# A change to a kernel

A Trainium2 kernel in raw Bass. Each change is traced through the code before it is run; then its result is given, and at the end why.

## The inputs

From the reference program:

~~~python
D_MODEL = 2048
BATCH = 1
SEQ = 512
DEPTH = 1
CHUNK = 64
Q_BLOCK = 128
ROPE_THETA = 10000.0
EPS = 1e-6
MIX_WIDTH = D_MODEL
HEAD_DIM = 128
A_WIDTH = MIX_WIDTH // 2
B_WIDTH = MIX_WIDTH - A_WIDTH
A_HEADS = A_WIDTH // HEAD_DIM
B_HEADS = B_WIDTH // HEAD_DIM
IDX_HEADS = 16
IDX_DIM = 64
TOPK_MAX = 256
SPLITS = (A_WIDTH, A_WIDTH, A_WIDTH, A_WIDTH, IDX_HEADS * IDX_DIM, IDX_DIM, IDX_HEADS,
          B_WIDTH, B_WIDTH, B_WIDTH, B_WIDTH)
N_IN = sum(SPLITS)
DEPTH_2 = 2
SB_HEADS = 8
SB_HEAD_DIM = 128
SB_WIDTH = SB_HEADS * SB_HEAD_DIM
POOL_WINDOWS = (2, 4, 8, 16)
POOL_GROUPS = len(POOL_WINDOWS)
POOL_WIDTH = D_MODEL - SB_WIDTH
POOL_GROUP_DIM = POOL_WIDTH // POOL_GROUPS
MIX_WIDTH_2 = SB_WIDTH + POOL_WIDTH
EVEN_IN = 4 * SB_WIDTH + 2 * POOL_WIDTH
BLOCK_Q = 128
RWKV_HEAD_DIM = 64
RWKV_HEADS = D_MODEL // RWKV_HEAD_DIM
DECAY_LORA = 96
ICLR_LORA = 96
GN_EPS = 64e-5
L2_EPS = 1e-12
LN_EPS = 1e-5
DEEPNORM_ALPHA = (2 * DEPTH_2) ** 0.25
def setup_inputs(seed=0):
    out = dict(first_inputs(seed))
    for name, value in second_inputs(seed + 1).items():
        if name != "x":
            out[name + "_2"] = value
    return out
def setup_inputs(seed=0):
    import zlib
    import numpy as np
    out = dict(_drawn_inputs(seed))
    spreads = {}
    factors = {'ada_b': 4.129,
     'norm_g': 8.0,
     'q_norm_g': 8.0,
     'k_norm_g': 8.0,
     'idx_k_norm_g': 8.0,
     'hgrn_lb_logits': 8.0,
     'hgrn_norm_g': 8.0,
     'ev_pool_scale_2': 4.14,
     'od_w1_2': 8.0,
     'od_w2_2': 8.0,
     'od_a0_2': 8.0,
     'od_k_k_2': 36.091,
     'od_k_a_2': 6.318,
     'od_gn_w_2': 6.85,
     'od_gn_b_2': 25.707}
    for name, (base, spread) in spreads.items():
        noise = np.random.default_rng([zlib.crc32(name.encode()), seed]).standard_normal(out[name].shape)
        drawn = base * np.exp(spread * noise) if base else spread * noise
        out[name] = jnp.asarray(drawn.astype(out[name].dtype))
    for name, factor in factors.items():
        out[name] = (out[name] * factor).astype(out[name].dtype)
    return out
~~~

## The kernel

This version passes the check below. Parts that the changes do not touch are left out, as marked.

~~~python
import math
from contextlib import ExitStack
import numpy as np
import concourse.bass as bass
from concourse import mybir
F32 = mybir.dt.float32
F32R = mybir.dt.float32r
I32 = mybir.dt.int32
ACT = mybir.ActivationFunctionType
ALU = mybir.AluOpType
AX = mybir.AxisListType
P = 128
SEQ = 512
# ... lines 14 to 19 stand in the diff
HEADS = 8
HD = 128
IDX_HEADS, IDX_DIM, N_SEL = 16, 64, 128
CH = 64
# ... lines 24 to 29 left out
IDX_SCALE = IDX_DIM ** -0.5
# ... lines 31 to 34 left out
G_KW = 0
G_QI = 1
G_ATT = G_QI + 2
G_HG = G_ATT + HEADS
G_OUT1 = G_HG + HEADS
G_EVA = G_OUT1 + 4
# ... lines 41 to 47 stand in the diff
_at = 0
for _name, _n in (("c", 16), ("ada_b", 48), ("norm_g", 16), ("qg", 1), ("kg", 1), ("ikg", 1), ("lb0", 8),
                  ("lb1", 8), ("hg", 1), ("pscale", 8), ("mu", 96), ("w0", 16), ("a0", 16), ("k_k", 16),
                  ("k_a", 16), ("r_k", 16), ("gn_w", 16), ("gn_b", 16), ("ln_g", 32), ("ln_b", 32), ("freq", 2)):
    COLS[_name] = _at
    _at += _n
NCOLS = _at
# ... lines 55 to 67 left out
COL_O = [sum(COL_W[:b]) for b in range(TB)]
CAUSAL = sum(ROW_W)
def wait(eng, sem, value):
    if not isinstance(value, int) or value > 0:
# ... lines 72 to 78 stand in the diff
            return ctx.enter_context(nc.sbuf_tensor(name, shape, dt))
        def sem(name):
            return ctx.enter_context(nc.semaphore(name))
        x1_d = nc.dram_tensor("x1_scratch", (KT, P, SEQ), F32).ap()
        rkvg_d = nc.dram_tensor("rkvg_scratch", (4, KT, P, SEQ), F32).ap()
        at = (nc.sbuf_base + 31) // 32 * 32
        WS = sb("WS", [P, (2 * KT + 4 * SKT) * SEQ])
# ... lines 86 to 90 left out
        WH = [placed(f"WH{r}", [P, SKT, GC], (2 * KT + SKT * r) * SEQ) for r in range(2)]
        WL = [placed(f"WL{r}", [P, SKT, GC], (2 * KT + SKT * (2 + r)) * SEQ) for r in range(2)]
        X = sb("X", [P, KT * SEQ])
        RAW = [sb(f"RAW{r}", [P, SKT * GC]) for r in range(2)]
        NWK = 18
        WK = sb("WK", [P, NWK * SEQ])
        TBL = sb("TBL", [P, CAUSAL + 4 * SEQ])
        COL = sb("COL", [P, NCOLS])
        MOD = sb("MOD", [P, 48])
# ... lines 100 to 105 left out
        OMU = sb("OMU", [P, 6 * KT])
        PJ = ctx.enter_context(nc.psum_tensor("PJ", [P, 4, SEQ], F32))
        AB = ctx.enter_context(nc.psum_tensor("AB", [P, 4, SEQ], F32))
# ... lines 109 to 111 left out
        def col(name, i=0):
            return COL[:, bass.ds(COLS[name] + i, 1)]
        def wk(i, n=1):
            return WK[:, i * SEQ:(i + n) * SEQ]
# ... lines 116 to 123 left out
        consts_in = sem("consts_in")
        x_in = sem("x_in")
        ada_in = [sem(f"ada_in{r}") for r in range(4)]
        cols_in = sem("cols_in")
        ada_used = sem("ada_used")
        ada_added = sem("ada_added")
        ones_set = sem("ones_set")
        row_sum = sem("row_sum")
# ... lines 132 to 138 stand in the diff
        x_sd = sem("x_sd")
        raw_in = [sem(f"raw_in{r}") for r in range(2)]
        wh_ready = sem("wh_ready")
        wl_ready = sem("wl_ready")
        slot_done = sem("slot_done")
        evac_a = sem("evac_a")
        evac_d = sem("evac_d")
        src_ready = sem("src_ready")
        xh_ready = sem("xh_ready")
        xl_ready = sem("xl_ready")
        table_in = sem("table_in")
        band_in = sem("band_in")
        S = {}
        def s(name):
            if name not in S:
                S[name] = sem(name)
            return S[name]
# ... lines 156 to 163 left out
        def ada_pe(pe, cg, b, squares=False):
            wait(pe, row_out, cg - 1)
            for k in range(SLOTS):
                pe.wait_ge(ada_in[k], 16 * cg + 16)
                for j in range(ADA_PE):
                    at = (k * SKT + j) * SEQ
# ... lines 170 to 187 left out
        def ada_act(act, cg, b):
            act.wait_ge(row_sum, cg + 1)
            wait(act, row_used, cg - 1)
            nc.scalar.activation(ada_row(b), AB[0:1, 2 + b, :], ACT.Copy).then_inc(row_out, 1)
        def ada_dve(dve, cg, b):
            wait(dve, row_sum, cg - 1)
            for k in range(SLOTS):
# ... lines 195 to 197 left out
                w, c = WK[:, (SKT * k + ADA_PE) * SEQ:SKT * (k + 1) * SEQ], SILU[:, SKT * k + ADA_PE:SKT * (k + 1)]
                if k == 0:
                    nc.vector.tensor_scalar(ada_sum(b), w, c, None, ALU.mult).then_inc(ada_added, 1)
# ... lines 201 to 207 stand in the diff
                wait(pe, xl_ready, KT * refill + SKT * (k + 1))
            wait(pe, wl_ready, g + 1)
# ... lines 210 to 249 stand in the diff
            evac()
            if steps is not None:
# ... lines 252 to 266 stand in the diff
            evac()
            if steps is not None:
# ... lines 269 to 275 stand in the diff
            for kt in tiles:
                wait(act, src_ready, KT * e + kt + 1)
                if kt % SKT == 0:
                    wait(act, slot_done, SLOTS * (G - 1) + kt // SKT + 1)
                nc.scalar.activation(tile(XH, kt), src(kt), ACT.Copy).then_inc(xh_ready, 1)
        def dve_refill(dve, e, src, tiles=range(KT)):
            for kt in tiles:
                wait(dve, xh_ready, KT * e + kt + 1)
                nc.vector.tensor_tensor(tile(XL, kt), src(kt), tile(XH, kt).bitcast(F32),
                                        ALU.subtract).then_inc(xl_ready, 1)
        def evac_act_plain(n0, n1, scale0=1.0):
            def f():
                if scale0 != 1.0:
                    nc.scalar.activation(wk(0), PJ[:, 0, :], ACT.Copy, scale=scale0)
                    nc.scalar.activation(wk(1), PJ[:, 1, :], ACT.Copy).then_inc(evac_a, 1)
                else:
                    nc.scalar.activation(WK[:, n0 * SEQ:n1 * SEQ].rearrange("p (b n) -> p b n", n=SEQ),
                                         PJ[:, n0:n1, :], ACT.Copy).then_inc(evac_a, 1)
            return f
        def evac_dve_plain(n0, n1):
            def f():
                nc.vector.tensor_copy(WK[:, n0 * SEQ:n1 * SEQ].rearrange("p (b n) -> p b n", n=SEQ),
                                      PJ[:, n0:n1, :]).then_inc(evac_d, 1)
            return f
# ... lines 300 to 418 left out
        def kw_act_pre(act):
            nc.scalar.drain()
            nc.scalar.activation(wk(4), wk(0), ACT.Square).then_inc(ix("sq"), 1)
# ... lines 422 to 436 left out
        def qi_pe(pe, u, k):
# ... lines 438 to 445 left out
            elif k == 1:
                wait(pe, ix("roped"), u + 1)
                n = 0
                for hh in range(8):
                    lo = (hh % 2) * IDX_DIM
# ... lines 451 to 458 left out
        def qi_act(act, u, k):
            if k == 1:
                for n in range(32):
# ... lines 462 to 464 left out
                    nc.scalar.activation(wk(13 + n % 2)[:, 0:ROW_W[b]], AB[:, n % 4, 0:ROW_W[b]], ACT.Relu,
                                         scale=IDX_SCALE).then_inc(ix("relu"), 1)
# ... lines 467 to 667 left out
        def out_act(act, g, n, gate, bank):
            def f():
                wait(act, s("res_added"), g)
                for j in (2, 3):
                    scale = MOD[:, bass.ds(32 + n + j, 1)] if gate else 1.0
                    m = nc.scalar.activation(wk(14 + j), bank[:, j, :], ACT.Copy, scale=scale)
                m.then_inc(evac_a, 1)
            return f
        def out_dve(dve, g, n, kind, bank, G):
            def f():
                if kind != 3:
                    wait(dve, s("res_in"), 16 * g + 16)
                for j in range(4):
                    if j == 2:
                        wait(dve, evac_a, G + 1)
                    y = bank[:, j, :] if j < 2 else wk(14 + j)
                    x = tile(X, n + j)
                    if kind == 1:
                        if j < 2:
                            m = nc.vector.scalar_tensor_tensor(x, y, MOD[:, bass.ds(32 + n + j, 1)], wk(j), ALU.mult,
                                                               ALU.add)
                        else:
                            m = nc.vector.tensor_tensor(x, y, wk(j), ALU.add)
                    else:
                        m = nc.vector.scalar_tensor_tensor(x, x if kind == 3 else wk(j), ALPHA, y, ALU.mult, ALU.add)
                    if j == 1:
                        m.then_inc(evac_d, 1)
                if kind == 1:
                    dve.drain().then_inc(s("res_added"), 1)
                else:
                    dve.drain().then_inc(s("res_added"), 1)
                    for j in range(4):
                        nc.vector.tensor_tensor(SUM, SUM, tile(X, n + j), ALU.add)
                        dve.drain()
            return f
# ... lines 703 to 788 left out
        def sb_dve(dve, h, k):
# ... lines 790 to 792 left out
            elif k == 1:
                z, a, sp = (WK[:, i * SEQ:i * SEQ + CAUSAL] for i in (4, 7, 10))
# ... lines 795 to 827 left out
        def pool_act_pre(act, g, G):
            wait(act, evac_d, G + 1)
            wait(act, s("mix_done"), PBASE + g)
            nc.scalar.activation(wk(14, 2), wk(2, 2), ACT.Silu).then_inc(pk("gs"), 1)
        def pool_pe(pe, g, k):
            if k == 0:
                wait(pe, evac_a, G_POOL + 1 + g)
# ... lines 835 to 849 left out
            elif k == 2:
                wait(pe, pk("copied"), g + 1)
                wait(pe, pk("w_in"), 16 * g + 16)
# ... lines 853 to 856 left out
                m.then_inc(pk("mixed"), 1)
        def pool_act(act, g, k):
            if k == 0:
                wait(act, pk("u_t"), g + 1)
                nc.scalar.activation(wk(4), AB[:, 0, :], ACT.Copy).then_inc(pk("u_a"), 1)
            elif k == 1:
                wait(act, pk("pooled"), g + 1)
                nc.scalar.activation(blocks4(wk(6, 2)), AB[:, 2:4, :], ACT.Copy).then_inc(pk("copied"), 1)
        blocks4 = lambda a: a.rearrange("p (b n) -> p b n", n=SEQ)
        def pool_dve(dve, g, k):
# ... lines 867 to 869 left out
            elif k == 2:
                wait(dve, pk("mixed"), g + 1)
# ... lines 872 to 876 left out
        s("mix_scaled")
        ZERO = SC[:, 5:6]
        def mix_act(act, e, k, G):
# ... lines 880 to 897 stand in the diff
                nc.scalar.activation(blocks4(wk(0, 2)), bank[:, 0:2, :], ACT.Copy).then_inc(evac_a, 1)
            return f
        def rw_dve(dve, n, bank):
            def f():
                wait(dve, s("rk_stored"), 16 * n)
                nc.vector.tensor_copy(blocks4(wk(2, 2)), bank[:, 2:4, :]).then_inc(evac_d, 1)
            return f
        def ws(i, n=1):
            buf, first = ((WS, 0) if i < 48 else (RAW[0], 48) if i < 52 else (RAW[1], 52) if i < 56 else
# ... lines 907 to 912 left out
        bank = lambda i: PJ[:, i, :] if i < 4 else AB[:, i - 4, :]
# ... lines 914 to 1021 left out
        def products(b, lhs, rhs, done, width=P):
# ... lines 1023 to 1184 left out
        def wv_dve(dve, p, more):
# ... lines 1186 to 1209 left out
            for c in range(1, NCH - 1):
                dve.wait_ge(wv("hop"), 6 * p + c)
                STT(wc(T_S, c + 1), bank(c % 2)[:, 0:P], DEC[:, c:c + 1], wc(T_GG, c), ALU.mult,
                    ALU.add).then_inc(wv("st"), 1)
# ... lines 1214 to 1218 left out
            V(ws(T_O), ws(T_O), bank(2), ALU.subtract).then_inc(wv("oc"), 1)
# ... lines 1220 to 1226 left out
            V(tile(WK, p), ws(T_O), ws(T_GS), ALU.mult).then_inc(wv("done"), 1)
# ... lines 1228 to 1234 left out
        def _(sp):
            sp.dma_start(COL[:, :], cols_d).then_inc(cols_in, 16)
            for k in range(SLOTS):
                sp.dma_start(WK[:, k * 4 * SEQ:(k + 1) * 4 * SEQ], ada_d[0, k]).then_inc(ada_in[k], 16)
            sp.dma_start(MAT[:, :], mats_d).then_inc(consts_in, 16)
            sp.dma_start(CI[:, :], causal_i_d).then_inc(consts_in, 16)
            sp.dma_start(MASK.bitcast(I32)[:, 0:SEQ], positions).then_inc(consts_in, 16)
            for q in range(4):
                sp.dma_start(X[:, q * 4 * SEQ:(q + 1) * 4 * SEQ].rearrange("p (k n) -> p k n", n=SEQ),
                             xT.rearrange("(k p) n -> p k n", p=P)[:, q * 4:(q + 1) * 4, :]).then_inc(x_in, 16)
            with sp.Fori(1, ADA_GROUPS) as cg:
                for k in range(SLOTS):
                    sp.wait_ge(ada_used, SLOTS * (cg - 1) + (k + 1))
                    sp.wait_ge(ada_added, SLOTS * (cg - 1) + (k + 1))
# ... lines 1249 to 1264 stand in the diff
            wv_load(sp, 0)
            wv_load_lora(sp, 0)
            with sp.Fori(0, PAIRS - 1) as p:
                sp.wait_ge(wv("lora"), p + 1)
                wv_load_lora(sp, p + 1)
                sp.wait_ge(wv("free"), p + 1)
# ... lines 1271 to 1277 stand in the diff
            sp.wait_ge(s("out_stored"), 16 * KT)
        @block.gpsimd
        def _(pool):
            pool.wait_ge(ix("roped"), 2)
            pool.dma_start(RESET, rows_d[:, 0:SEQ]).then_inc(table_in, 16)
            pool.wait_ge(s("mix_done"), HEADS)
            pool.dma_start(BAND, band_d).then_inc(band_in, 16)
            pool.wait_ge(s("mix_done"), 2 * HEADS)
            for g in range(4):
                wait(pool, s("res_added"), g)
                src = xT.rearrange("(k p) n -> p k n", p=P)
                pool.dma_start(blocks4(wk(0, 4)), src[:, 4 * g:4 * g + 4, :]).then_inc(s("res_in"), 16)
                pool.wait_ge(s("res_added"), g + 1)
                pool.dma_start(x1_d[4 * g:4 * g + 4].rearrange("k p n -> p k n"),
                               blocks4(X[:, 4 * g * SEQ:4 * (g + 1) * SEQ])).then_inc(s("res_stored"), 16)
            for g in range(4):
                pool.wait_ge(s("mix_done"), PBASE if g == 0 else PBASE + g)
                pool.dma_start(WP, wpool_d[g]).then_inc(pk("w_in"), 16)
# ... lines 1296 to 1301 left out
            for n in range(16):
                m, g = n // 4, n % 4
                pool.wait_ge(evac_a, G_RW + n + 1)
                pool.wait_ge(evac_d, G_RW + n + 1)
                pool.dma_start(rkvg_d[m, 4 * g:4 * g + 4].rearrange("k p n -> p k n"),
                               blocks4(wk(0, 4))).then_inc(s("rk_stored"), 16)
            pool.wait_ge(s("rk_stored"), 256)
            pool.wait_ge(wl_ready, SLOTS * G_OUT3)
            pool.wait_ge(slot_done, SLOTS * G_OUT3)
            pool.dma_start(RSET, rows_d[:, 0:SEQ]).then_inc(s("reset_in"), 16)
# ... lines 1312 to 1316 left out
        def _(pe):
# ... lines 1318 to 1336 left out
            def pe_out(G0, refill, steps=None):
                pe_group(pe, G0, refill=refill, bank=PJ, ago=1, steps=steps)
                pe_group(pe, G0 + 1, bank=AB, ago=1)
                with pe.Fori(1, 2) as i:
                    pe_group(pe, G0 + 2 * i, bank=PJ, ago=1)
                    pe_group(pe, G0 + 2 * i + 1, bank=AB, ago=1)
# ... lines 1343 to 1349 left out
            pe_group(pe, G_POOL, steps=lambda k: sb_pe(pe, HEADS - 1, k))
            with pe.Fori(1, 4) as g:
                pe_group(pe, G_POOL + g, steps=lambda k: pool_pe(pe, g - 1, k))
            for k in range(5):
# ... lines 1354 to 1364 stand in the diff
                pe_inputs(pe, 0, i)
            for i in range(9):
                pe_matrices(pe, 0, i)
# ... lines 1368 to 1374 stand in the diff
            act.wait_ge(cols_in, 16)
            nc.scalar.activation(SILU, COL[:, COLS["c"]:COLS["c"] + KT], ACT.Silu).then_inc(silu_c, 1)
            ada_act(act, 0, 0)
            for kt in range(KT):
# ... lines 1379 to 1381 left out
                nc.scalar.activation(wk(16 + kt % 2), tile(X, kt), ACT.Square).then_inc(x_sq, 1)
# ... lines 1383 to 1385 left out
            for j, t in enumerate((COS, SIN, COSI, SINI)):
                nc.scalar.activation(t, t, ACT.Sin)
            nc.scalar.drain().then_inc(angles, 1)
# ... lines 1389 to 1404 stand in the diff
                      pre=lambda: att_act_pre(act, 0, G_ATT))
            with act.Fori(1, HEADS) as h:
                act_group(act, G_ATT + h, evac_act_plain(0, 2), steps=lambda k: att_act(act, h - 1, k),
                          pre=lambda: att_act_pre(act, h, G_ATT + h))
            act_group(act, G_HG, evac_act_plain(0, 2), steps=lambda k: att_act(act, HEADS - 1, k),
                      pre=lambda: hg_act_pre(act, 0, G_HG))
            with act.Fori(1, HEADS) as h:
                act_group(act, G_HG + h, evac_act_plain(0, 2), steps=lambda k: hg_act(act, h - 1, k),
                          pre=lambda: hg_act_pre(act, h, G_HG + h))
            for k in range(3):
                act_refill(act, 1, lambda kt: tile(X, kt), G_OUT1, range(SKT * k, SKT * (k + 1)))
                if k == 0:
# ... lines 1417 to 1426 stand in the diff
            act_group(act, G_EVA, evac_act_plain(0, 2, ATT_SCALE), pre=lambda: sb_act_pre(act, 0, G_EVA))
            with act.Fori(1, HEADS) as h:
                act_group(act, G_EVA + h, evac_act_plain(0, 2, ATT_SCALE), steps=lambda k: sb_act(act, h - 1, k),
                          pre=lambda: sb_act_pre(act, h, G_EVA + h))
            act_group(act, G_POOL, evac_act_plain(0, 2), steps=lambda k: sb_act(act, HEADS - 1, k),
                      pre=lambda: pool_act_pre(act, 0, G_POOL))
            with act.Fori(1, 4) as g:
                act_group(act, G_POOL + g, evac_act_plain(0, 2), steps=lambda k: pool_act(act, g - 1, k),
                          pre=lambda: pool_act_pre(act, g, G_POOL + g))
# ... lines 1436 to 1454 stand in the diff
            act.wait_ge(wv("zero"), 2)
            for i in range(LEVELS):
                act_inputs(act, 0, i)
            act_matrices(act, 0)
            with act.Fori(0, PAIRS - 1) as p:
                wv_act(act, p, True)
            wv_act(act, PAIRS - 1, False)
# ... lines 1462 to 1468 stand in the diff
            for j, b in enumerate((PJ, AB)):
                act_group(act, G_OUT3 + 2 + j, out_act(act, 10 + j, 8 + 4 * j, False, b), last=j == 1)
            ln_act(act, 1)
        @block.vector
        def _(dve):
# ... lines 1474 to 1480 left out
            nc.vector.tensor_scalar(OMU[:, :], COL[:, COLS["mu"]:COLS["mu"] + 6 * KT], -1.0, 1.0, ALU.mult, ALU.add)
# ... lines 1482 to 1507 left out
            for cg in range(5, 9):
                ada_dve(dve, cg, cg % 2)
                if cg == 5:
                    dve.wait_ge(x_sd, 1)
                    nc.vector.reciprocal(wk(16), wk(16))
                    dve.drain()
                for kt in range(4 * (cg - 5), 4 * (cg - 4)):
                    nc.vector.tensor_tensor(tile(X, kt), tile(X, kt), wk(16), ALU.mult)
            ada_dve(dve, 9, 1)
# ... lines 1517 to 1524 stand in the diff
            dve.drain()
            nc.vector.tensor_tensor(LB[:, :], LB[:, :], SMALL[:, 64:72], ALU.mult)
            dve.drain()
            nc.vector.tensor_scalar(OMLB[:, :], LB[:, :], -1.0, 1.0, ALU.mult, ALU.add)
            dve.wait_ge(row_used, ADA_GROUPS)
            nc.vector.tensor_tensor(MOD[:, :], AB[:, 1, 0:48], COL[:, COLS["ada_b"]:COLS["ada_b"] + 48], ALU.add)
            dve.drain()
            nc.vector.scalar_tensor_tensor(MOD[:, 16:32], MOD[:, 16:32], 1.0,
# ... lines 1533 to 1546 stand in the diff
                if k:
                    dve_split(dve, G_ATT, k + 1)
                qi_dve(dve, 1, k)
# ... lines 1550 to 1553 left out
            dve_group(dve, G_HG, evac_dve_plain(2, 4), steps=lambda k: att_dve(dve, HEADS - 1, k),
                      pre=lambda: hg_dve_pre(dve, 0))
            with dve.Fori(1, HEADS) as h:
                dve_group(dve, G_HG + h, evac_dve_plain(2, 4), steps=lambda k: hg_dve(dve, h - 1, k),
                          pre=lambda: hg_dve_pre(dve, h))
            dve.drain().then_inc(src_ready, KT - 1)
            for k in range(3):
                dve_refill(dve, 1, lambda kt: tile(X, kt), range(SKT * k, SKT * (k + 1)))
                if k == 0:
# ... lines 1563 to 1573 stand in the diff
            dve.drain().then_inc(src_ready, KT)
            dve_refill(dve, 2, lambda kt: tile(X, kt))
            dve_group(dve, G_EVA, evac_dve_plain(2, 4))
            with dve.Fori(1, HEADS) as h:
                dve_group(dve, G_EVA + h, evac_dve_plain(2, 4), steps=lambda k: sb_dve(dve, h - 1, k))
            dve_group(dve, G_POOL, evac_dve_plain(2, 4), steps=lambda k: sb_dve(dve, HEADS - 1, k))
            with dve.Fori(1, 4) as g:
                dve_group(dve, G_POOL + g, evac_dve_plain(2, 4), steps=lambda k: pool_dve(dve, g - 1, k))
            for k in range(5):
                pool_dve(dve, 3, k)
            dve.drain().then_inc(src_ready, KT)
# ... lines 1585 to 1603 stand in the diff
            dve.wait_ge(wv("zero"), 2)
            for i in range(6):
                dve_inputs(dve, 0, i)
# ... lines 1607 to 1610 left out
            with dve.Fori(0, PAIRS - 1) as p:
                wv_dve(dve, p, True)
            wv_dve(dve, PAIRS - 1, False)
            nc.vector.memset(SUM, 0.0)
            dve.drain().then_inc(src_ready, KT)
            for k in range(2):
                dve_split(dve, G_OUT3, k)
            dve_refill(dve, 10, lambda kt: wk(kt))
            with dve.Fori(0, 1) as i:
                for j, b in enumerate((PJ, AB)):
                    G = G_OUT3 + 2 * i + j
                    dve_group(dve, G, out_dve(dve, 8 + 2 * i + j, 8 * i + 4 * j, 3, b, G))
            for j, b in enumerate((PJ, AB)):
                G = G_OUT3 + 2 + j
                dve_group(dve, G, out_dve(dve, 10 + j, 8 + 4 * j, 3, b, G), last=j == 1)
            ln_dve(dve, 1)
def constants():
# ... lines 1628 to 1650 left out
        for first in range(2):
# ... lines 1652 to 1656 left out
    for j, half in enumerate((64, 32)):
        inv = (10000.0 ** (-np.arange(half, dtype=np.float32) / np.float32(half)).astype(np.float64)).astype(np.float32)
        freq[:, j] = inv[i % half]
    return mats, causal, np.ascontiguousarray(reset), band.reshape(P, -1), freq
# ... lines 1661 to 1667 stand in the diff
         od_r_k_2, od_gn_w_2, od_gn_b_2, od_w_o_2, ln_g_2, ln_b_2):
    mats, causal, reset, band, freq = constants()
    cols = np.concatenate(
        [by_channel(c), by_channel(ada_b), by_channel(norm_g), by_channel(q_norm_g), by_channel(k_norm_g),
         by_channel(np.tile(np.asarray(idx_k_norm_g).reshape(-1), 2)), by_channel(hgrn_lb_logits),
         by_channel(hgrn_norm_g), by_channel(ev_pool_scale_2),
# ... lines 1674 to 1693 stand in the diff
        for h in range(HEADS):
            put(np.concatenate([w_in[:, base + 1024 * i + P * h:base + 1024 * i + P * (h + 1)] for i in range(4)],
                               axis=1))
    for g in range(4):
        put(np.asarray(w_out)[0][:, GC * g:GC * (g + 1)])
    for h in range(HEADS):
        put(np.concatenate([ev[:, 1024 * i + P * h:1024 * i + P * (h + 1)] for i in range(4)], axis=1))
    for g in range(4):
# ... lines 1702 to 1713 stand in the diff
    return {
# ... lines 1715 to 1721 stand in the diff
    from concourse.bass_utils import run_bass_kernel_spmd as _run
    nc = _bacc.Bacc("TRN2", target_bir_lowering=False, num_devices=1)
    arrays = pack(**{k: np.asarray(v) for k, v in inputs.items()})
# ... lines 1725 to 1730 left out
~~~

## The check

Each version is built for the chip and then run in the instruction-level simulator with its race detector on. The run must end, and the outputs must be finite and agree with the reference within bounds. A version can fail by a data race, a semaphore race, a deadlock, NaN or inf, wrong values, a read of memory that it has not written, or a refusal by the build. The simulator fills memory that was never written with NaN and refuses most reads of bytes that still belong to an earlier tile.

## Change 1, to the kernel above

~~~diff
--- before.py
+++ after.py
@@ -14,6 +14,8 @@
 D = 2048
 KT = D // P
 TB = SEQ // P
+LORA = 96
+KW_W = 256
 SLOTS = 4
 SKT = KT // SLOTS
 GC = 512
@@ -41,7 +43,7 @@
 G_POOL = G_EVA + HEADS
 G_OUT2 = G_POOL + 4
 G_LORA = G_OUT2 + 4
-G_RW = G_LORA + 2
+G_RW = G_LORA + 1
 G_OUT3 = G_RW + 16
 GROUPS = G_OUT3 + 4
 COLS = {}
@@ -72,7 +74,7 @@
         eng.wait_ge(sem, value)
 def tile(buf, i):
     return buf[:, bass.ds(i * SEQ, SEQ)]
-def build(nc, xT, positions, cols_d, mats_d, causal_i_d, rows_d, band_d, wpool_d, lora_d, ada_d, w_d, out):
+def build(nc, xT, positions, cols_d, mats_d, causal_i_d, rows_d, band_d, wpool_d, lora_d, lora1_d, kw_d, ada_d, w_d, out):
     ctx = ExitStack()
     with ctx:
         def sb(name, shape, dt=F32):
@@ -132,7 +134,6 @@
         row_out = sem("row_out")
         row_used = sem("row_used")
         silu_c = sem("silu_c")
-        mod_done = sem("mod_done")
         angles = sem("angles")
         x_sq = sem("x_sq")
         x_sq_used = sem("x_sq_used")
@@ -201,7 +202,9 @@
                 else:
                     nc.vector.scalar_tensor_tensor(ada_sum(b), w, c, ada_sum(b), ALU.mult,
                                                    ALU.add).then_inc(ada_added, 1)
-        def pe_slot(pe, G, k, refill=None, tiles=4, bank=None):
+        def narrow(buf, w):
+            return buf[:, 0:SKT * w].rearrange("p (j n) -> p j n", j=SKT)
+        def pe_slot(pe, G, k, refill=None, tiles=4, bank=None, width=P):
             bank = PJ if bank is None else bank
             g = SLOTS * G + k
             if refill is not None:
@@ -210,40 +213,58 @@
             for n in range(tiles):
                 for j in range(SKT):
                     kt = SKT * k + j
-                    hi = WH[k % 2][:, j, n * P:(n + 1) * P]
-                    lo = WL[k % 2][:, j, n * P:(n + 1) * P]
+                    hi = WH[k % 2][:, j, n * width:(n + 1) * width]
+                    lo = WL[k % 2][:, j, n * width:(n + 1) * width]
                     xh, xl = tile(XH, kt), tile(XL, kt)
                     first, last = k == 0 and j == 0, k == SLOTS - 1 and j == SKT - 1
-                    nc.tensor.matmul(bank[:, n, :], hi, xh, start=first, stop=False)
-                    nc.tensor.matmul(bank[:, n, :], hi, xl, start=False, stop=False)
-                    m = nc.tensor.matmul(bank[:, n, :], lo, xh, start=False, stop=last)
+                    nc.tensor.matmul(bank[0:width, n, :], hi, xh, start=first, stop=False)
+                    nc.tensor.matmul(bank[0:width, n, :], hi, xl, start=False, stop=False)
+                    m = nc.tensor.matmul(bank[0:width, n, :], lo, xh, start=False, stop=last)
             m.then_inc(slot_done, 1)
-        def pe_group(pe, G, steps=None, refill=None, tiles=4, bank=None, ago=0):
+        def pe_group(pe, G, steps=None, refill=None, tiles=4, bank=None, ago=0, width=P):
             wait(pe, evac_a, G - ago)
             wait(pe, evac_d, G - ago)
             for k in range(SLOTS):
-                pe_slot(pe, G, k, refill, tiles, bank)
+                pe_slot(pe, G, k, refill, tiles, bank, width)
                 if steps is not None:
                     steps(k)
             if steps is not None:
                 steps(4)
-        def act_split(act, G, k):
+        def act_split(act, G, k, w=GC):
             g = SLOTS * G + k
             wait(act, raw_in[k % 2], 16 * (2 * G + k // 2 + 1))
             wait(act, slot_done, g - 1)
-            nc.scalar.activation(WH[k % 2][:, :, :], RAW[k % 2][:, :].rearrange("p (j n) -> p j n", j=SKT),
-                                 ACT.Copy).then_inc(wh_ready, 1)
-        def dve_split(dve, G, k):
+            nc.scalar.activation(WH[k % 2][:, :, 0:w], narrow(RAW[k % 2], w), ACT.Copy).then_inc(wh_ready, 1)
+        def dve_split(dve, G, k, w=GC):
             g = SLOTS * G + k
             wait(dve, wh_ready, g + 1)
-            nc.vector.tensor_tensor(WL[k % 2][:, :, :], RAW[k % 2][:, :].rearrange("p (j n) -> p j n", j=SKT),
-                                    WH[k % 2][:, :, :].bitcast(F32), ALU.subtract).then_inc(wl_ready, 1)
-        def act_group(act, G, evac, steps=None, pre=None, last=False):
+            nc.vector.tensor_tensor(WL[k % 2][:, :, 0:w], narrow(RAW[k % 2], w),
+                                    WH[k % 2][:, :, 0:w].bitcast(F32), ALU.subtract).then_inc(wl_ready, 1)
+        s("lora_scaled")
+        def dve_lora_split(dve, G, k):
+            raw = narrow(RAW[k % 2], 4 * LORA)
+            wait(dve, raw_in[k % 2], 16 * (2 * G + k // 2 + 1))
+            for m in range(2):
+                at = COLS["mu"] + KT * m + SKT * k
+                nc.vector.tensor_tensor(raw[:, :, (2 + m) * LORA:(3 + m) * LORA], raw[:, :, m * LORA:(m + 1) * LORA],
+                                        COL[:, at:at + SKT].unsqueeze(2).to_broadcast([P, SKT, LORA]), ALU.mult)
+            dve.drain()
+            nc.vector.tensor_tensor(raw[:, :, 0:2 * LORA], raw[:, :, 0:2 * LORA], raw[:, :, 2 * LORA:4 * LORA],
+                                    ALU.subtract).then_inc(s("lora_scaled"), 1)
+            dve_split(dve, G, k, 4 * LORA)
+        def act_kw_split(act, G, k):
+            act_split(act, G, k, KW_W)
+        def dve_kw_split(dve, G, k):
+            dve_split(dve, G, k, KW_W)
+        def act_lora_split(act, G, k):
+            act.wait_ge(s("lora_scaled"), k + 1)
+            act_split(act, G, k, 4 * LORA)
+        def act_group(act, G, evac, steps=None, pre=None, last=False, split=act_split, next_split=act_split):
             for k in range(SLOTS):
                 if 0 < k < SLOTS - 1:
-                    act_split(act, G, k + 1)
+                    split(act, G, k + 1)
                 elif k and not last:
-                    act_split(act, G + 1, 0)
+                    next_split(act, G + 1, 0)
                 if k < SLOTS - 1 and steps is not None:
                     steps(k)
             wait(act, slot_done, SLOTS * (G + 1))
@@ -252,15 +273,15 @@
                 steps(3)
                 steps(4)
             if not last:
-                act_split(act, G + 1, 1)
+                next_split(act, G + 1, 1)
             if pre is not None:
                 pre()
-        def dve_group(dve, G, evac, steps=None, pre=None, last=False):
+        def dve_group(dve, G, evac, steps=None, pre=None, last=False, split=dve_split, next_split=dve_split):
             for k in range(SLOTS):
                 if 0 < k < SLOTS - 1:
-                    dve_split(dve, G, k + 1)
+                    split(dve, G, k + 1)
                 elif k and not last:
-                    dve_split(dve, G + 1, 0)
+                    next_split(dve, G + 1, 0)
                 if k < SLOTS - 1 and steps is not None:
                     steps(k)
             wait(dve, slot_done, SLOTS * (G + 1))
@@ -269,7 +290,7 @@
                 steps(3)
                 steps(4)
             if not last:
-                dve_split(dve, G + 1, 1)
+                next_split(dve, G + 1, 1)
             if pre is not None:
                 pre()
         def act_refill(act, e, src, G, tiles=range(KT)):
@@ -880,18 +901,25 @@
             for kt in range(SKT * k, SKT * (k + 1)):
                 wait(act, xl_ready, KT * e + kt - 7)
                 nc.scalar.activation(wk(4 + kt % 8), tile(X, kt), ACT.Identity, bias=ZERO,
-                                     scale=OMU[:, bass.ds(KT * (e - 4) + kt, 1)]).then_inc(s("mix_scaled"), 1)
+                                     scale=OMU[:, bass.ds(KT * (e - 3) + kt, 1)]).then_inc(s("mix_scaled"), 1)
             act_refill(act, e, lambda kt: wk(4 + kt % 8), G, range(SKT * k, SKT * (k + 1)))
         def mix_dve(dve, e, k):
             for kt in range(SKT * k, SKT * (k + 1)):
                 mixed = wk(4 + kt % 8)[:, 1:SEQ]
-                wait(dve, s("mix_scaled"), KT * (e - 4) + kt + 1)
-                nc.vector.scalar_tensor_tensor(mixed, tile(X, kt)[:, 0:SEQ - 1], col("mu", KT * (e - 4) + kt),
+                wait(dve, s("mix_scaled"), KT * (e - 5) + kt + 1)
+                nc.vector.scalar_tensor_tensor(mixed, tile(X, kt)[:, 0:SEQ - 1], col("mu", KT * (e - 3) + kt),
                                                mixed, ALU.mult, ALU.add).then_inc(src_ready, 1)
             dve_refill(dve, e, lambda kt: wk(4 + kt % 8), range(SKT * k, SKT * (k + 1)))
         TW, TA = TBL[:, 4 * SEQ:5 * SEQ], TBL[:, 5 * SEQ:6 * SEQ]
-        LORA = 96
         s("rk_stored")
+        def lora_act(act):
+            nc.scalar.activation(blocks4(wk(12, 2))[0:LORA], AB[0:LORA, 2:4, :], ACT.Copy).then_inc(evac_a, 1)
+        def lora_dve(dve):
+            dve.wait_ge(evac_a, G_LORA + 1)
+            for m, t in enumerate((TW, TA)):
+                nc.vector.tensor_copy(t[0:LORA, 0:1], AB[0:LORA, m, 0:1])
+                nc.vector.tensor_tensor(t[0:LORA, 1:SEQ], AB[0:LORA, m, 1:SEQ], wk(12 + m)[0:LORA, 0:SEQ - 1], ALU.add)
+            dve.drain().then_inc(evac_d, 1)
         def rw_act(act, n, bank):
             def f():
                 wait(act, s("rk_stored"), 16 * n)
@@ -1249,16 +1277,26 @@
                     sp.dma_start(WK[:, k * 4 * SEQ:(k + 1) * 4 * SEQ],
                                  ada_d[bass.ds(cg, 1), k, :, :].rearrange("a p n -> (a p) n")
                                  ).then_inc(ada_in[k], 16)
-            for k in range(SLOTS):
-                wait(sp, wl_ready, k - 1)
-                sp.dma_start(RAW[k % 2][:, :], w_d[0, k]).then_inc(raw_in[k % 2], 16)
-            def w_load(G):
+            def w_load_narrow(G, weights, w):
+                for k in range(SLOTS):
+                    wait(sp, wl_ready, SLOTS * G + (k - 1))
+                    sp.dma_start(RAW[k % 2][:, 0:SKT * w], weights[k]).then_inc(raw_in[k % 2], 16)
+            def w_load_lora(G):
                 for k in range(SLOTS):
                     sp.wait_ge(wl_ready, SLOTS * G + (k - 1))
-                    sp.dma_start(RAW[k % 2][:, :], w_d[bass.ds(G, 1), k, :, :].rearrange("a p n -> (a p) n")
+                    sp.dma_start(narrow(RAW[k % 2], 4 * LORA)[:, :, 0:2 * LORA],
+                                 lora1_d[k].rearrange("p (j n) -> p j n", j=SKT)).then_inc(raw_in[k % 2], 16)
+            def w_load(G, first=G_QI):
+                for k in range(SLOTS):
+                    sp.wait_ge(wl_ready, SLOTS * G + (k - 1))
+                    sp.dma_start(RAW[k % 2][:, :], w_d[bass.ds(G - first, 1), k, :, :].rearrange("a p n -> (a p) n")
                                  ).then_inc(raw_in[k % 2], 16)
-            with sp.Fori(1, G_OUT3) as G:
+            w_load_narrow(G_KW, kw_d, KW_W)
+            with sp.Fori(G_QI, G_LORA) as G:
                 w_load(G)
+            w_load_lora(G_LORA)
+            with sp.Fori(G_RW, G_OUT3) as G:
+                w_load(G, G_QI + 1)
             sp.wait_ge(s("rk_stored"), 256)
             sp.wait_ge(wl_ready, SLOTS * G_OUT3)
             sp.wait_ge(slot_done, SLOTS * G_OUT3)
@@ -1271,7 +1309,7 @@
                 wv_load(sp, p + 1)
             sp.wait_ge(wv("done"), PAIRS)
             with sp.Fori(G_OUT3, GROUPS) as G:
-                w_load(G)
+                w_load(G, G_QI + 1)
             for kt in range(KT):
                 sp.wait_ge(s("ln_out"), KT + kt + 1)
                 sp.dma_start(out[kt], tile(X, kt)).then_inc(s("out_stored"), 16)
@@ -1354,11 +1392,10 @@
                 pool_pe(pe, 3, k)
             pe_out(G_OUT2, 3)
             ln_pe(pe, 0)
-            pe_group(pe, G_LORA, refill=4, tiles=1)
-            pe_group(pe, G_LORA + 1, refill=5, tiles=1, bank=AB, ago=1)
+            pe_group(pe, G_LORA, refill=4, bank=AB, ago=1, width=LORA)
             with pe.Fori(0, 4) as m:
                 for g in range(4):
-                    pe_group(pe, G_RW + 4 * m + g, refill=6 + m if g == 0 else None, bank=(PJ, AB)[g % 2], ago=1)
+                    pe_group(pe, G_RW + 4 * m + g, refill=5 + m if g == 0 else None, bank=(PJ, AB)[g % 2], ago=1)
             pe.wait_ge(evac_a, G_OUT3)
             pe.wait_ge(evac_d, G_OUT3)
             for i in range(LEVELS):
@@ -1368,7 +1405,7 @@
             with pe.Fori(0, PAIRS - 1) as p:
                 wv_pe(pe, p, True)
             wv_pe(pe, PAIRS - 1, False)
-            pe_out(G_OUT3, 10)
+            pe_out(G_OUT3, 9)
             ln_pe(pe, 1)
         @block.scalar
         def _(act):
@@ -1389,16 +1426,16 @@
             act.wait_ge(x_sq_used, KT)
             nc.scalar.activation(wk(16), AB[:, 0, :], ACT.Sqrt, bias=SC[:, 0:1]).then_inc(x_sd, 1)
             nc.scalar.activation(SMALL[:, 64:80], COL[:, COLS["lb0"]:COLS["lb0"] + 16], ACT.Exp)
-            nc.scalar.drain().then_inc(mod_done, 1)
+            nc.scalar.drain().then_inc(x_sd, 1)
             ada_act(act, 5, 1)
             with act.Fori(3, ADA_GROUPS // 2) as i:
                 for b in range(2):
                     ada_act(act, 2 * i + b, b)
             act.wait_ge(consts_in, 48)
             for k in range(2):
-                act_split(act, 0, k)
+                act_split(act, 0, k, KW_W)
             act_refill(act, 0, lambda kt: tile(X, kt), 0)
-            act_group(act, G_KW, evac_act_plain(0, 1), pre=lambda: kw_act_pre(act))
+            act_group(act, G_KW, evac_act_plain(0, 1), pre=lambda: kw_act_pre(act), split=act_kw_split)
             act_group(act, G_QI, evac_act_plain(0, 2), steps=lambda k: kw_act(act, k))
             act_group(act, G_QI + 1, evac_act_plain(0, 2), steps=lambda k: qi_act(act, 0, k))
             act_group(act, G_ATT, evac_act_plain(0, 2), steps=lambda k: qi_act(act, 1, k),
@@ -1417,10 +1454,13 @@
                     hg_act(act, HEADS - 1, 0)
                 hg_act(act, HEADS - 1, k + 1)
             hg_act(act, HEADS - 1, 4)
-            def act_out(G0, done, gate):
-                with act.Fori(0, 2) as i:
+            def act_out(G0, done, gate, next_split=act_split):
+                with act.Fori(0, 1) as i:
                     for j, bank in enumerate((PJ, AB)):
                         act_group(act, G0 + 2 * i + j, out_act(act, done + 2 * i + j, 8 * i + 4 * j, gate, bank))
+                for j, bank in enumerate((PJ, AB)):
+                    act_group(act, G0 + 2 + j, out_act(act, done + 2 + j, 8 + 4 * j, gate, bank),
+                              next_split=next_split if j else act_split)
             act_refill(act, 1, lambda kt: tile(X, kt), G_OUT1, range(KT - SKT, KT))
             act_out(G_OUT1, 0, True)
             act_refill(act, 2, lambda kt: tile(X, kt), G_EVA)
@@ -1436,19 +1476,18 @@
             for k in range(5):
                 pool_act(act, 3, k)
             act_refill(act, 3, lambda kt: tile(X, kt), G_OUT2)
-            act_out(G_OUT2, 4, False)
+            act_out(G_OUT2, 4, False, act_lora_split)
             ln_act(act, 0)
             act.drain()
-            for k in range(SLOTS):
-                mix_act(act, 4, k, G_LORA)
-            act_group(act, G_LORA, lambda: nc.scalar.activation(TW, PJ[:, 0, :], ACT.Tanh).then_inc(evac_a, 1),
-                      steps=lambda k: k < SLOTS and mix_act(act, 5, k, G_LORA + 1))
-            act_group(act, G_LORA + 1, lambda: nc.scalar.drain().then_inc(evac_a, 1),
-                      steps=lambda k: k < SLOTS and mix_act(act, 6, k, G_RW))
+            act_refill(act, 4, lambda kt: tile(X, kt), G_LORA)
+            act_group(act, G_LORA, lambda: lora_act(act), steps=lambda k: k < SLOTS and mix_act(act, 5, k, G_RW),
+                      split=act_lora_split)
+            act.wait_ge(evac_d, G_LORA + 1)
+            nc.scalar.activation(TW[0:LORA], TW[0:LORA], ACT.Tanh)
             with act.Fori(0, 3) as m:
                 for g in range(4):
                     act_group(act, G_RW + 4 * m + g, rw_act(act, 4 * m + g, (PJ, AB)[g % 2]),
-                              steps=(lambda k: k < SLOTS and mix_act(act, 7 + m, k, G_RW + 4 * m + 4)) if g == 3
+                              steps=(lambda k: k < SLOTS and mix_act(act, 6 + m, k, G_RW + 4 * m + 4)) if g == 3
                               else None)
             for g in range(4):
                 act_group(act, G_RW + 12 + g, rw_act(act, 12 + g, (PJ, AB)[g % 2]), last=g == 3)
@@ -1462,7 +1501,7 @@
             act.wait_ge(wv("done"), PAIRS)
             for k in range(2):
                 act_split(act, G_OUT3, k)
-            act_refill(act, 10, lambda kt: wk(kt), G_OUT3)
+            act_refill(act, 9, lambda kt: wk(kt), G_OUT3)
             with act.Fori(0, 1) as i:
                 for j, b in enumerate((PJ, AB)):
                     act_group(act, G_OUT3 + 2 * i + j, out_act(act, 8 + 2 * i + j, 8 * i + 4 * j, False, b))
@@ -1517,8 +1556,8 @@
             with dve.Fori(5, ADA_GROUPS // 2) as i:
                 for b in range(2):
                     ada_dve(dve, 2 * i + b, b)
-            nc.vector.drain().then_inc(x_sd, 1)
-            dve.wait_ge(mod_done, 1)
+            nc.vector.drain()
+            dve.wait_ge(x_sd, 2)
             nc.vector.tensor_tensor(LB[:, :], SMALL[:, 64:72], SMALL[:, 72:80], ALU.add)
             dve.drain()
             nc.vector.reciprocal(LB[:, :], LB[:, :])
@@ -1533,14 +1572,14 @@
                                            COL[:, COLS["norm_g"]:COLS["norm_g"] + 16], ALU.add, ALU.mult)
             dve.drain()
             for k in range(2):
-                dve_split(dve, 0, k)
+                dve_kw_split(dve, 0, k)
             for k in range(SLOTS):
                 tiles = range(SKT * k, SKT * (k + 1))
                 for kt in tiles:
                     nc.vector.tensor_scalar(tile(X, kt), tile(X, kt), MOD[:, 16 + kt:17 + kt], MOD[:, kt:kt + 1],
                                             ALU.mult, ALU.add).then_inc(src_ready, 1)
                 dve_refill(dve, 0, lambda kt: tile(X, kt), tiles)
-            dve_group(dve, G_KW, evac_dve_plain(1, 2))
+            dve_group(dve, G_KW, evac_dve_plain(1, 2), split=dve_kw_split)
             dve_group(dve, G_QI, evac_dve_plain(2, 4), steps=lambda k: kw_dve(dve, k))
             dve_group(dve, G_QI + 1, evac_dve_plain(2, 4), steps=lambda k: qi_dve(dve, 0, k))
             for k in range(3):
@@ -1563,11 +1602,15 @@
                     hg_dve(dve, HEADS - 1, 0)
                 hg_dve(dve, HEADS - 1, k + 1)
             hg_dve(dve, HEADS - 1, 4)
-            def dve_out(G0, done, kind):
-                with dve.Fori(0, 2) as i:
+            def dve_out(G0, done, kind, next_split=dve_split):
+                with dve.Fori(0, 1) as i:
                     for j, bank in enumerate((PJ, AB)):
                         G = G0 + 2 * i + j
                         dve_group(dve, G, out_dve(dve, done + 2 * i + j, 8 * i + 4 * j, kind, bank, G))
+                for j, bank in enumerate((PJ, AB)):
+                    G = G0 + 2 + j
+                    dve_group(dve, G, out_dve(dve, done + 2 + j, 8 + 4 * j, kind, bank, G),
+                              next_split=next_split if j else dve_split)
             dve.drain().then_inc(src_ready, 1)
             dve_refill(dve, 1, lambda kt: tile(X, kt), range(KT - SKT, KT))
             dve_out(G_OUT1, 0, 1)
@@ -1585,19 +1628,18 @@
             dve_refill(dve, 3, lambda kt: tile(X, kt))
             nc.vector.memset(SUM, 0.0)
             dve.drain()
-            dve_out(G_OUT2, 4, 2)
+            dve_out(G_OUT2, 4, 2, dve_lora_split)
             ln_dve(dve, 0)
-            for k in range(SLOTS):
-                mix_dve(dve, 4, k)
-            dve.wait_ge(s("ln_out"), KT)
-            dve_group(dve, G_LORA, lambda: dve.drain().then_inc(evac_d, 1),
-                      steps=lambda k: k < SLOTS and mix_dve(dve, 5, k))
-            dve_group(dve, G_LORA + 1, lambda: nc.vector.tensor_copy(TA, AB[:, 0, :]).then_inc(evac_d, 1),
-                      steps=lambda k: k < SLOTS and mix_dve(dve, 6, k))
+            for kt in range(KT):
+                dve.wait_ge(s("ln_out"), kt + 1)
+                nc.vector.drain().then_inc(src_ready, 1)
+                dve_refill(dve, 4, lambda kt: tile(X, kt), range(kt, kt + 1))
+            dve_group(dve, G_LORA, lambda: lora_dve(dve), steps=lambda k: k < SLOTS and mix_dve(dve, 5, k),
+                      split=dve_lora_split)
             with dve.Fori(0, 3) as m:
                 for g in range(4):
                     dve_group(dve, G_RW + 4 * m + g, rw_dve(dve, 4 * m + g, (PJ, AB)[g % 2]),
-                              steps=(lambda k: k < SLOTS and mix_dve(dve, 7 + m, k)) if g == 3 else None)
+                              steps=(lambda k: k < SLOTS and mix_dve(dve, 6 + m, k)) if g == 3 else None)
             for g in range(4):
                 dve_group(dve, G_RW + 12 + g, rw_dve(dve, 12 + g, (PJ, AB)[g % 2]), last=g == 3)
             dve.wait_ge(s("reset_in"), 16)
@@ -1661,7 +1703,8 @@
 def by_channel(v):
     return np.ascontiguousarray(np.asarray(v).reshape(-1, P).T)
 def pack_group(w):
-    return w.reshape(SLOTS, SKT, P, GC).transpose(0, 2, 1, 3).reshape(SLOTS, P, SKT * GC)
+    n = w.shape[1]
+    return np.ascontiguousarray(w.reshape(SLOTS, SKT, P, n).transpose(0, 2, 1, 3).reshape(SLOTS, P, SKT * n))
 def pack(x, c, positions, ada_w, ada_b, norm_g, w_in, q_norm_g, k_norm_g, idx_k_norm_g, hgrn_lb_logits,
          hgrn_norm_g, w_out, ev_w_in_2, ev_w_pool_2, ev_pool_scale_2, ev_w_out_2, od_mu_2, od_w_r_2, od_w_k_2,
          od_w_v_2, od_w_g_2, od_w0_2, od_w1_2, od_w2_2, od_a0_2, od_a1_2, od_a2_2, od_k_k_2, od_k_a_2,
@@ -1674,20 +1717,20 @@
          by_channel(np.asarray(od_mu_2)[0][[1, 4, 0, 2, 3, 5]]), by_channel(od_w0_2),
          by_channel(od_a0_2), by_channel(od_k_k_2), by_channel(od_k_a_2), by_channel(od_r_k_2),
          by_channel(od_gn_w_2), by_channel(od_gn_b_2), by_channel(ln_g_2), by_channel(ln_b_2), freq], axis=1)
-    w = np.empty((GROUPS, SLOTS, P, SKT * GC), np.float32)
+    w = np.empty((GROUPS - 2, SLOTS, P, SKT * GC), np.float32)
     w_in, ev, at = np.asarray(w_in)[0], np.asarray(ev_w_in_2)[0], 0
     def put(columns):
         nonlocal at
         w[at] = pack_group(columns)
         at += 1
-    def padded(*parts):
-        z = np.zeros((D, GC), np.float32)
+    def padded(width, *parts):
+        z = np.zeros((D, width), np.float32)
         for first, a in parts:
             z[:, first:first + a.shape[1]] = a
         return z
     iq = 4 * 1024
     ik, iw, rq = iq + 1024, iq + 1088, iq + 1104
-    put(padded((0, w_in[:, ik:iw]), (64, w_in[:, ik:iw]), (128, w_in[:, iw:rq])))
+    kw = pack_group(padded(KW_W, (0, w_in[:, ik:iw]), (64, w_in[:, ik:iw]), (128, w_in[:, iw:rq])))
     for g in range(2):
         put(w_in[:, iq + GC * g:iq + GC * (g + 1)])
     for base in (0, rq):
@@ -1702,12 +1745,11 @@
         put(np.concatenate([ev[:, b + 256 * g:b + 256 * (g + 1)] for b in (4096, 5120)], axis=1))
     for g in range(4):
         put(np.asarray(ev_w_out_2)[0][:, GC * g:GC * (g + 1)])
-    for m in (od_w1_2, od_a1_2):
-        put(padded((0, np.asarray(m)[0])))
     for m in (od_w_r_2, od_w_k_2, od_w_v_2, od_w_g_2, od_w_o_2):
         for g in range(4):
             put(np.asarray(m)[0][:, GC * g:GC * (g + 1)])
-    assert at == GROUPS
+    assert at == GROUPS - 2
+    lora1 = pack_group(np.concatenate([np.asarray(od_w1_2)[0], np.asarray(od_a1_2)[0]], axis=1))
     ada = np.stack([pack_group(np.asarray(ada_w)[0][:, GC * g:GC * (g + 1)]) for g in range(ADA_GROUPS)])
     lora = np.concatenate([np.asarray(od_w2_2)[0], np.asarray(od_a2_2)[0]], axis=1)
     wpool = np.asarray(ev_w_pool_2)[0].reshape(4, 2, P, 256).transpose(0, 2, 1, 3).reshape(4, P, SEQ)
@@ -1715,7 +1757,7 @@
         "xT": np.ascontiguousarray(np.asarray(x)[0].T),
         "positions": np.ascontiguousarray(np.broadcast_to(np.asarray(positions), (P, SEQ))),
         "cols": np.ascontiguousarray(cols), "mats": mats, "causal": causal, "rows": reset, "band": band,
-        "wpool": np.ascontiguousarray(wpool), "lora": np.ascontiguousarray(lora), "ada": ada, "w": w,
+        "wpool": np.ascontiguousarray(wpool), "lora": np.ascontiguousarray(lora), "lora1": lora1, "kw": kw, "ada": ada, "w": w,
     }
 def kernel(**inputs):
     import concourse.bacc as _bacc
~~~

### Trace

1. The diff in order.
 - Constants: `LORA`, `KW_W = 256`, `G_RW = G_LORA + 1`, so later groups move down by one.
 - `build` takes `lora1_d, kw_d`; `mod_done` goes.
 - `narrow`, `width`, `w`: part-width views of RAW, WH, WL; matmuls into `bank[0:width]`.
 - `dve_lora_split`, `act_lora_split`, `lora_scaled`: scaling in RAW by `mu`.
 - `split`/`next_split` hooks in both group functions.
 - `mix_act`/`mix_dve`: new bases `e - 3`, `e - 5`.
 - `lora_act`, `lora_dve`: AB banks 0..3, wk(12..13), TW, TA.
 - SP loads: KW narrow, LORA two thirds of nothing but the first 192 columns per j, `w_d` indexed by `G - first`.
 - PE: one LORA group on AB; refills 4, 5+m, 9.
 - ACT: `x_sd` second increment, refill 4, Tanh in place. DVE: wait `x_sd` 2, refill 4 tile by tile.
 - Pack: `w` has GROUPS-2 entries; `lora1`, `kw` added.

2. Weight indices. Is each group given its own weights? `w_load(G)` in `Fori(G_QI, G_LORA)`: G=1 reads w[0], the first QI put. G=G_LORA-1 reads w[G_LORA-2], the last OUT2 group. `w_load(G, G_QI + 1)`: G_RW reads w[G_LORA-1], the first put of `od_w_r_2`. G=GROUPS-1 reads w[GROUPS-3], the last of GROUPS-2. All agree with `assert at == GROUPS - 2`.

3. `raw_in` counts. The splits wait for `16 * (2 * G + k // 2 + 1)`. Each group still posts one DMA per k, KW and LORA included: at LORA, k=0 gives 2G+1 completions on `raw_in[0]`, k=2 gives 2G+2. Consistent. The DMA for k waits `wl_ready` 4G+k-1, so the split two slots back is finished on DVE; that split waited `wh_ready`, so ACT had read RAW too. Two DMAs on one `raw_in` are thereby separated, since a split waits for the first before raising `wl_ready`.

4. RAW columns in LORA. The DMA writes columns 0:192 of each 384-wide row; 4*384=1536 fits 2048. Are 192:384 written before being read? The two multiplies write `(2 + m) * LORA:(3 + m) * LORA`, m=0 192:288, m=1 288:384. `dve.drain()` precedes the subtract that reads them. The subtract raises `lora_scaled`; ACT waits k+1 and then reads all 384. `dve_split` reads after `wh_ready` g+1, which follows ACT's read, which followed the subtract. The same-engine read-after-write that the Trainium skill's VectorE page warns about is thus covered. Could the multiplies overwrite 192:384 under an older reader? For slot 0, their last readers were the split of (G_OUT2+3, slot 2), finished before this DMA by `wl_ready` 4G-1.

5. Who calls which split? In group G_OUT2+3 (j=1) the hook is the lora one: k=3 gives (G_LORA,0), the end gives (G_LORA,1). Group G_LORA with `split=` gives slots 2 and 3, then the default for G_RW 0 and 1. `lora_scaled` reaches 1,2,3,4 in that order. For KW: two explicit, two by `split=`, next default. WH/WL columns 0:256 suffice for two 128-wide tiles; the evacuations `evac_act_plain(0, 1)` and `evac_dve_plain(1, 2)` use only banks 0 and 1. The PE call for G_KW is left out, so its tile count is unseen.

6. Arithmetic. The mixture is x(1-mu) + mu*shift(x). Columns 0:192 become W - mu W, columns 192:384 are mu W. `mu` rows are ordered `[1, 4, 0, 2, 3, 5]`, so m=0 is w and m=1 is a, with `KT * m + SKT * k` picking channel tile SKT*k+j. With width 96, bank n takes columns 96n: AB0 w, AB1 a, AB2 mu w, AB3 mu a. `lora_dve` adds wk(12+m)[0:511] to AB[m, 1:512], and column 0 has no shifted term. Correct. Other mixes: e=5 uses index 2 (r), e=8 uses 5 (g); six blocks exist.

7. PSUM reuse. G_LORA writes AB with `ago=1`, waiting for `evac_a` and `evac_d` only up to G_LORA - 1. G_OUT2+3 used AB as well; its evacuation makes the count G_LORA. Is PE free to overwrite AB early? `refill=4` makes slot 0 wait `xl_ready` 64+4. Those come from DVE after `dve_out` and `ln_dve`, and after `xh_ready`, which ACT raises after `act_out` and all of `ln_act`. Both AB readers are before it, as are any readers of the norm's sums. Closed by the `xl_ready` wait.
 G_RW on PJ waits for count G_LORA; PJ was last used by G_LORA-2. G_RW+1 on AB waits G_LORA+1, which includes both `lora_act` and the drain in `lora_dve`.
 Four tiles use four banks, each with `start` only at k=0, j=0, so no group's written bits are cleared by another. Within the LORA evacuation ACT reads banks 2:4 and DVE starts on 0 and 1 only after `evac_a`.

8. Refill counts. `src_ready` gets 16 single increments from drains at e=4, total 80. e=5 starts at 81 through the mix operations. `mix_scaled` base for e=5 is 0. `mix_act` kt=0 at e=5 waits `xl_ready` 73, kt=8 waits 81: slot kt%8=0 has been read. PE waits 5+m at g=0 and 9 at the output; e=9 follows e=8 with no gap.
 DVE's tile loop: wait `ln_out` kt+1, drain, then `xh_ready` 64+kt+1. ACT is past `ln_act` and takes `src_ready` 65+kt. The visible waits have no cycle. X is final for DVE by `ln_out`.

9. Deadlock across the LORA group. ACT k=0: mix tiles 0..3, refill waiting `slot_done` 4*G_LORA+1, given by PE slot 0. DVE k=0 matches it. k=1: DVE needs the DMA for slot 2, which SP issues at `wl_ready` 4G+1, reached in the preceding group. ACT needs `lora_scaled` 3 afterwards. Evacuation: ACT increments without waiting for DVE, and DVE then waits. ACT waits `evac_d` G_LORA+1 only after its final split, with the `wh_ready`, `mix_scaled`, `xh_ready` and `evac_a` counts that DVE needs already issued. It drains.

10. wk(12..13), TW and TA. The mixes touch wk(4..11), rw touches 0..3, so wk(12..13) is untouched meanwhile. The DVE writes of TW finish at the drain; Tanh on ACT waits for that. Its PE reader comes after `evac_a` G_OUT3, raised by later ACT instructions; the Trainium skill's PSUM page states that the ScalarE queue is strict FIFO. Rows 96..127 of TW no longer receive values; the reading code is left out. `lora` itself has 96 rows.

11. `x_sd`. Both increments now come from ACT: Sqrt, then the drain after Exp. DVE waits 1 for Sqrt and 2 for SMALL. The value 2 can no longer be met by DVE's own drain. Other waits on it, if any, are in lines left out.

12. Loop changes. `Fori(0, 1)` plus two static groups covers numbers done..done+3 and tiles 0,4,8,12, as before. Operand legality: PSUM reads start at partition 0, each add has one PSUM input, outputs are fp32 in SBUF.

13. Weighing. No fault appears in the printed lines. The riskiest access is LORA's write into AB under `ago=1`, closed by the `xl_ready` wait of refill 4. What remains open is in lines left out: G_KW's tile count and the rows of TW read later. The forecast is a pass.

Verdict before the run: it passes the check (chance of passing: 84 in 100).

### Result

The version deadlocked.

~~~text
DeadlockException: Deadlock detected!
simulate(): machine quiescent with 18 timeline(s) still parked — deadlock:
  core 0 I-12090: parked on SemWait { wait: SyncWait { sync_type: semaphore, id: 126, ant_name: Some("xh_ready"), wait_mode: sem_ge_imm, wait_value: Some(161), wait_reg: None }, receive_overhead_ns: 7 }
  core 0 I-12267: parked on SemWait { wait: SyncWait { sync_type: semaphore, id: 96, ant_name: Some("barrier_Pool_Activation_PE_DVE_SP_gather"), wait_mode: sem_ge_imm, wait_value: Some(4), wait_reg: None }, receive_overhead_ns: 8 }
  core 0 I-12291: parked on SemWait { wait: SyncWait { sync_type: semaphore, id: 121, ant_name: Some("wl_ready"), wait_mode: sem_ge_reg, wait_value: None, wait_reg: Some("SP_tmp_265") }, receive_overhead_ns: 0 }
[cut]
~~~

## Trying a fix

One timeline waits for `xh_ready` 161. The wait in `dve_refill` is `KT * e + kt + 1`; with `KT` 16 that is 161 at `e` 10, `kt` 0, exactly `dve_refill(dve, 10, lambda kt: wk(kt))` in the vector block. The change removed one refill: the merged LORA group uses 4, the mixtures 5 to 8, so the output refill is 9. `act_refill` and `pe_out` went from 10 to 9, but this line kept 10. ACT's sixteen tiles for refill 9 end `xh_ready` at 160, so DVE never writes XL and PE never gets `xl_ready` 148. The parked barrier wait for 4 is likely a consequence; the message is cut. The repair must give DVE refill number 9, whose first wait is 145. An extra increment elsewhere would only hide the mismatch. The other printed refills agree.

~~~diff
--- before.py
+++ after.py
@@ -1658,5 +1658,5 @@
             for k in range(2):
                 dve_split(dve, G_OUT3, k)
-            dve_refill(dve, 10, lambda kt: wk(kt))
+            dve_refill(dve, 9, lambda kt: wk(kt))
             with dve.Fori(0, 1) as i:
                 for j, b in enumerate((PJ, AB)):
~~~

DVE will wait for `xh_ready` 145 to 160, which ACT supplies while waiting for `src_ready` 145 to 160. The drains and mixtures bring `src_ready` to 144 and the drain before this refill to 160. `xl_ready` then reaches 148 for slot 0 and 160 at the end, as PE expects. The patch adds no access. The deadlock could have hidden wrong values, such as unseen readers of TW rows 96 to 127, but the narrow groups count out correctly. Chance of passing: 90 in 100.

The patched version passed the check.

The run confirms that DVE's refill now meets ACT's count and that the outputs agree with the reference; the patched version was not run on a chip. The patch cures the fault and gives up nothing of the change. The forecast's "drains and mixtures bring `src_ready` to 144" is not exact: the first sixteen come from `tensor_scalar` operations. The one hunk was tested alone, and no other printed place needs mending.

## Why change 1 failed

The rule is that a greater-or-equal wait above every count that will be posted never ends. It comes from the code's arithmetic and the message. Before the change ACT, DVE and PE all numbered the output refill 10, and the two LORA mixtures supplied indices 4 and 5, so the counts matched. A chip would hang too: the Trainium skill's page on debugging hangs lists an unsatisfiable set of semaphore waits as a cause. That chip run was not made.

The trace in hindsight. Step 8 went wrong. It states "PE waits 5+m at g=0 and 9 at the output; e=9 follows e=8 with no gap". What it says of PE holds, but "no gap" is false for DVE, whose call kept 10. It checked the index for PE, and step 1 noted "refills 4, 5+m, 9" only under PE. The DVE call of the same refill was assumed to have moved with the others. No hunk shows that call; only the kernel listing prints it, so a reading of the diff alone misses it.

Step 9 stopped its deadlock search at the LORA group, and step 13 declared no fault in the printed lines. Step 1's "two thirds of nothing" is meaningless: the load fills 192 of each 384 columns.

To carry over. When a change removes one refill and renumbers the rest, list every call that takes the index on each engine, unchanged lines included, and compare the highest wait value with the total that the producer posts.
